# A change to a kernel

A Trainium2 kernel in raw Bass. Each change is traced through the code before it is run; then its result is given, and at the end why.

## The inputs

From the reference program:

~~~python
D_MODEL = 1024
BATCH = 1
SEQ = 2048
DEPTH = 1
CHUNK = 64
HEAD_DIM = 64
ROPE_THETA = 10000.0
NORM_EPS = 1e-6
NEG_INF = -1e30
A_Q_HEADS = 8
A_KV_HEADS = 2
A_GROUP = A_Q_HEADS // A_KV_HEADS
WINDOW = 128
A_BAND = WINDOW // CHUNK
B_HEADS = 8
B_PREV_CHUNKS = 8
B_BAND = B_PREV_CHUNKS + 1
REL_CLIP = 256
N_REL = 2 * REL_CLIP + 1
A_Q_W = A_Q_HEADS * HEAD_DIM
A_KV_W = A_KV_HEADS * HEAD_DIM
B_W = B_HEADS * HEAD_DIM
MIX_W = A_Q_W + B_W
D_IN = A_Q_W + 2 * A_KV_W + 3 * B_W
MEM_LEN = 256
X_HEADS = 4
X_HEAD_DIM = D_MODEL // X_HEADS
D_FF = -(-8 * D_MODEL // (3 * 256)) * 256
kernel_name = 'hymba_style_chunk_streaming_block'
_drawn_inputs = setup_inputs
def setup_inputs(seed: int = 0) -> dict:
    key = jax.random.key(seed)
    ks = jax.random.split(key, 24)
    f32 = jnp.float32
    def nrm(k, shape, scale):
        return jax.random.normal(k, shape, f32) * scale
    def gain(k, n):
        return 1.0 + 0.05 * jax.random.normal(k, (DEPTH, n), f32)
    x = jax.random.normal(ks[0], (BATCH, SEQ, D_MODEL), f32)
    mem = jax.random.normal(ks[1], (BATCH, MEM_LEN, D_MODEL), f32)
    offset = jax.random.randint(ks[2], (BATCH, 1), 0, 4096, dtype=jnp.int32)
    positions = (offset + jnp.arange(SEQ, dtype=jnp.int32)[None, :]).astype(jnp.int32)
    return {
        'x': x,
        'mem': mem,
        'positions': positions,
        'g_mix': gain(ks[3], D_MODEL),
        'w_in': nrm(ks[4], (DEPTH, D_MODEL, D_IN), D_MODEL ** -0.5),
        'b_in': nrm(ks[5], (DEPTH, D_IN), 0.02),
        'sinks': nrm(ks[6], (DEPTH, A_Q_HEADS), 0.5),
        'rel_bias': nrm(ks[7], (DEPTH, B_HEADS, N_REL), 0.1),
        'g_grp_a': gain(ks[8], A_Q_W),
        'g_grp_b': gain(ks[9], B_W),
        'w_out': nrm(ks[10], (DEPTH, MIX_W, D_MODEL), MIX_W ** -0.5),
        'g_cross': gain(ks[11], D_MODEL),
        'g_mem': gain(ks[12], D_MODEL),
        'w_cq': nrm(ks[13], (DEPTH, D_MODEL, D_MODEL), D_MODEL ** -0.5),
        'w_ckv': nrm(ks[14], (DEPTH, D_MODEL, 2 * D_MODEL), D_MODEL ** -0.5),
        'w_co': nrm(ks[15], (DEPTH, D_MODEL, D_MODEL), D_MODEL ** -0.5),
        'g_ffn': gain(ks[16], D_MODEL),
        'w_gate': nrm(ks[17], (DEPTH, D_MODEL, D_FF), D_MODEL ** -0.5),
        'w_up': nrm(ks[18], (DEPTH, D_MODEL, D_FF), D_MODEL ** -0.5),
        'w_down': nrm(ks[19], (DEPTH, D_FF, D_MODEL), D_FF ** -0.5),
        'g_final': 1.0 + 0.05 * jax.random.normal(ks[20], (D_MODEL,), f32),
    }
def setup_inputs(seed=0):
    import zlib
    import numpy as np
    out = dict(_drawn_inputs(seed))
    spreads = {}
    factors = {'sinks': 8.0, 'g_cross': 8.0, 'g_mem': 8.0, 'g_ffn': 8.0}
    for name, (base, spread) in spreads.items():
        noise = np.random.default_rng([zlib.crc32(name.encode()), seed]).standard_normal(out[name].shape)
        drawn = base * np.exp(spread * noise) if base else spread * noise
        out[name] = __import__('jax').numpy.asarray(drawn.astype(out[name].dtype))
    for name, factor in factors.items():
        out[name] = (out[name] * factor).astype(out[name].dtype)
    return out
~~~

## The kernel

This version passes the check below. Parts that the changes do not touch are left out, as marked.

~~~python
import math
from contextlib import ExitStack, nullcontext
import numpy as np
import concourse.bass as bass
from concourse import mybir
F32 = mybir.dt.float32
F32R = mybir.dt.float32r
I32 = mybir.dt.int32
ALU = mybir.AluOpType
ACT = mybir.ActivationFunctionType
AX = mybir.AxisListType
P = 128
D = 1024
SEQ = 2048
HALF = SEQ // 2
KT = D // P
NT = SEQ // P
HT = HALF // P
BANK = 512
# ... lines 20 to 29 left out
MEM = 256
MT = MEM // P
# ... lines 32 to 38 left out
def split3(pe, out, l_hi, l_lo, r_hi, r_lo, first, last):
    pe.matmul(out, l_hi, r_hi, start=first, stop=False)
    pe.matmul(out, l_hi, r_lo, start=False, stop=False)
    return pe.matmul(out, l_lo, r_hi, start=False, stop=last)
def raw(ap):
    return ap.bitcast(F32)
# ... lines 45 to 67 left out
class Norm:
    def __init__(self, room, groups=1, x=None):
        self.room = room
        self.groups = groups
        self.x = room.sb("x", [P, 2, D]) if x is None else x
        self.xn = room.sb("xn", [P, 2, D])
        self.gain = room.sb("gain", [P, D])
# ... lines 75 to 79 left out
        self.s_gain = room.sem("s_gain")
        self.s_x = [room.sem(f"s_x{j}") for j in range(2)]
# ... lines 82 to 87 left out
        self.s_lo = room.sem("s_turned_lo")
# ... lines 89 to 95 left out
    def start_dve(self, dve):
        dve.sem_inc(self.s_xn, RING)
        dve.sem_inc(self.s_lo, RING)
        dve.wait_ge(self.s_gain, 16)
    def start_pe(self, pe):
        pe.sem_inc(self.s_turned, 2 * RING)
    def act_square(self, act, n, j, use):
        x = self.x[:, j, :]
        if use is not None:
            act.wait_ge(self.s_x[j], 16 * use + 16)
        act.wait_ge(self.s_rs, free(n))
        act.wait_ge(self.s_turned, 2 * n + 2)
        w = D // self.groups
# ... lines 109 to 112 left out
    def pool_rsqrt(self, pool, n, j):
# ... lines 114 to 116 left out
        pool.tensor_scalar(self.ms[:, j, :], self.ss[:, j, :], float(self.groups) / D, EPS,
# ... lines 118 to 121 left out
    def dve_scale(self, dve, n, j):
# ... lines 123 to 125 left out
        w = D // self.groups
        for g in range(self.groups):
            cols = slice(g * w, (g + 1) * w)
            last = dve.scalar_tensor_tensor(self.xn[:, j, cols], x[:, cols], self.rs[:, j, g:g + 1],
                                            self.gain[:, cols], ALU.mult, ALU.mult)
        last.then_inc(self.s_xn, 1)
    def pe_turn(self, pe, ident, n, j):
        pe.wait_ge(self.s_xn, made(n))
        for b in range(2):
            pe.wait_ge(self.s_lo, 2 * n + b + 1)
# ... lines 136 to 144 left out
    def act_whole(self, act, n, b, out):
        act.wait_ge(self.s_turned, 2 * n + b + 1 + 2 * RING)
        act.activation(out, self.turned[b][:, :].rearrange("p (k t) -> p k t", k=4),
                       ACT.Copy).then_inc(self.s_lo, 1)
    def dve_lo(self, dve, n, b, out, hi):
        dve.wait_ge(self.s_hi, 2 * n + b + 1)
        dve.tensor_tensor(out, self.turned[b][:, :].rearrange("p (k t) -> p k t", k=4), raw(hi),
                          ALU.subtract).then_inc(self.s_lo, 1)
# ... lines 153 to 157 left out
def stage_tables(nc, positions, freq, rel_rev, cos_d, sin_d, ext_d, bias_d):
    with ExitStack() as ctx:
# ... lines 160 to 186 left out
        with nc.Block() as block:
            @block.sync
            def _(sp):
                sp.dma_start(pos_i[:, :], positions.to_broadcast([P, SEQ])).then_inc(s_in, 16)
                sp.dma_start(fr[:, :], freq).then_inc(s_in, 16)
                sp.dma_start(rel[:, :, :].rearrange("p h r -> p (h r)"),
                             rel_rev.rearrange("(a h) r -> a (h r)", a=1).to_broadcast([P, 8 * N_REL])
# ... lines 194 to 234 left out
            def _(pool):
                flat = (B_WIN * P - 1) - REL_CLIP
                pool.wait_ge(s_rel, 16)
                pool.tensor_scalar(ext[:, :, 0:flat], rel[:, :, 0:1].to_broadcast([P, 8, flat]), 8.0, 1.0,
# ... lines 239 to 250 left out
def stage_memory(nc, mem, g_mem, w_k, w_v, kx_d, vx_d):
    with ExitStack() as ctx:
        room = Room(nc, ctx, "mem")
        norm = Norm(room)
# ... lines 255 to 262 left out
        v_out = room.sb("v_out", [P, 2, MT, D], F32R)
# ... lines 264 to 267 left out
        s_lo = room.sem("s_w_lo")
# ... lines 269 to 276 left out
        def target(kind, m, t, part):
            if kind == "k":
                return k_out[:, part, m, :]
            return v_out[:, part, t, m * VW:(m + 1) * VW]
        with nc.Block() as block:
            @block.sync
            def _(sp):
                for j in range(MT):
                    sp.dma_start(norm.x[:, j, :], mem[j * P:(j + 1) * P, :]).then_inc(norm.s_x[j], 16)
                sp.dma_start(norm.gain[:, :], g_mem.to_broadcast([P, D])).then_inc(norm.s_gain, 16)
                for n, (kind, m, w) in enumerate(items):
                    if n >= 3:
                        sp.wait_ge(s_lo, n - 2)
# ... lines 290 to 292 left out
                for part in range(2):
                    sp.dma_start(kx_d[part], raw(k_out[:, part, :, :].rearrange("p m t -> p (m t)"))).then_inc(s_out, 16)
                    sp.dma_start(vx_d[part], raw(v_out[:, part, :, :].rearrange("p t d -> p (t d)"))).then_inc(s_out, 16)
                sp.wait_ge(s_out, 64)
            @block.gpsimd
            def _(pool):
# ... lines 299 to 302 left out
                for n, (kind, m, w) in enumerate(items):
                    pool.wait_ge(s_hi, n + 1)
                    pool.tensor_tensor(w_lo[:, n % 2, 0:w], w_raw[:, n % 3, 0:w], raw(w_hi[:, n % 2, 0:w]),
                                       ALU.subtract).then_inc(s_lo, 1)
# ... lines 307 to 318 left out
            def _(dve):
# ... lines 320 to 335 left out
                for n, (kind, m, w) in enumerate(items):
                    for t in (range(1) if kind == "k" else range(MT)):
                        dve.wait_ge(s_ohi, a + 1)
                        dve.tensor_tensor(target(kind, m, t, 1), acc[a % 2][:, 0:VW],
                                          raw(target(kind, m, t, 0)), ALU.subtract).then_inc(s_olo, 1)
# ... lines 341 to 344 left out
            def _(pe):
# ... lines 346 to 349 left out
                pe.wait_ge(norm.s_lo, 2 * MT + RING)
                a = 0
                for n, (kind, m, w) in enumerate(items):
                    pe.wait_ge(s_lo, n + 1)
# ... lines 354 to 368 left out
def stage_qkv(nc, x, g_mix, w_qk, b_qk, w_v, b_v, cos_d, sin_d, qk_d, v_d):
    with ExitStack() as ctx:
        room = Room(nc, ctx, "qkv")
        norm = Norm(room)
# ... lines 373 to 411 left out
        with nc.Block() as block:
            @block.sync
            def _(sp):
                def load_x(hf, i, j):
                    n = hf * HT + i * 2 + j
                    sp.wait_ge(norm.s_xn, free(n))
                    sp.dma_start(norm.x[:, j, :], x[bass.ds(n * P, P), :]).then_inc(norm.s_x[j], 16)
# ... lines 419 to 423 left out
                sp.dma_start(norm.gain[:, :], g_mix.to_broadcast([P, D])).then_inc(norm.s_gain, 16)
                sp.dma_start(bias[:, :], b_qk).then_inc(s_const, 16)
                sp.dma_start(bias_v[:, :], b_v.to_broadcast([P, 2 * V_GROUP])).then_inc(s_const, 16)
# ... lines 427 to 439 left out
            def _(pool):
# ... lines 441 to 443 left out
                def split(n, j, use, used, w):
# ... lines 445 to 450 left out
                    pool.tensor_tensor(w_lo[:, j, 0:w], w_raw[:, j, 0:w], raw(w_hi[:, j, 0:w]),
# ... lines 452 to 466 left out
            def _(act):
# ... lines 468 to 474 left out
                def store(o, j, hi_at, lo_at, w):
                    act.wait_ge(s_ohi, o + 1)
                    act.dma_start(hi_at, raw(o_hi[:, j, 0:w])).then_inc(s_st[j], 16)
                    act.wait_ge(s_olo, made(o))
                    act.dma_start(lo_at, raw(o_lo[:, j, 0:w])).then_inc(s_st[j], 16)
                def qk_at(part, m, hf):
                    return qk_d[part, bass.ds(m, 1), :, bass.ds(hf * HALF, HALF)].rearrange("a p t -> p (a t)")
                with act.Fori(0, 2) as hf:
# ... lines 483 to 493 left out
                    for first, pairs, rotated in blocks():
                        with act.Fori(first, first + pairs) as i:
# ... lines 496 to 522 left out
            def _(dve):
# ... lines 524 to 530 left out
                def low(o, j, w):
                    dve.wait_ge(s_ohi, o + 1)
                    dve.tensor_tensor(o_lo[:, j, 0:w], y[:, j, 0:w], raw(o_hi[:, j, 0:w]),
                                      ALU.subtract).then_inc(s_olo, 1)
                with dve.Fori(0, 2) as hf:
# ... lines 536 to 543 left out
                    for first, pairs, rotated in blocks():
                        with dve.Fori(first, first + pairs) as i:
# ... lines 546 to 581 left out
            def _(pe):
# ... lines 583 to 585 left out
                with pe.Fori(0, 2) as hf:
# ... lines 587 to 589 left out
                    pe.wait_ge(norm.s_lo, hf * (2 * HT) + 2 * HT + RING)
# ... lines 591 to 615 left out
def stage_attention(nc, group, qk_d, v_d, mix_d, bias_d, sinks8):
# ... lines 617 to 644 left out
    with ExitStack() as ctx:
# ... lines 646 to 648 left out
        k_t = [room.sb(f"k{part}", [P, 2, kheads, SEQ], F32R) for part in range(2)]
# ... lines 650 to 696 left out
        with nc.Block() as block:
            @block.sync
            def _(sp):
                if is_a:
                    sp.dma_start(sink[:, :], sinks8.to_broadcast([P, 8])).then_inc(s_const, 16)
                with body(sp) as g:
                    for pp in range(pairs):
                        j = pp % 2
                        sp.wait_ge(s_o, g * NB + (pp - 1) * per_pair + EARLY)
                        for part in range(2):
                            half = slice(part * HD, (part + 1) * HD)
                            at = q0 + pp if is_a else bass.ds(q0 + g * pairs + pp, 1)
                            if is_a:
                                src = qk_d[part, at, :, :].rearrange("(h r) t -> r h t", h=2)
                            else:
                                src = qk_d[part, at, :, :].rearrange("a (h r) t -> r (a h) t", h=2)
                            sp.dma_start(raw(q_t[half, j, :, :]), src).then_inc(s_ld[j], 16)
                        for part in range(2):
                            for copy_at in (slice(0, HD), slice(HD, P)):
                                if is_a and pp % 2 == 0:
                                    kv = pp // 2
                                    sp.dma_start(raw(k_t[part][copy_at, kv, 0, :]),
                                                 qk_d[part, k0 + kv, 0:HD, :]).then_inc(s_ld[j], 16)
                                if not is_a:
                                    at = bass.ds(k0 + g * pairs + pp, 1)
                                    sp.dma_start(raw(k_t[part][copy_at, j, :, :]),
                                                 qk_d[part, at, :, :].rearrange("a (h r) t -> r (a h) t", h=2)
# ... lines 724 to 748 left out
            def _(act):
# ... lines 750 to 768 left out
                def store(g, pp):
# ... lines 770 to 772 left out
                    act.dma_start(mix_d[:, cols].rearrange("(i p) c -> p i c", p=P),
# ... lines 774 to 786 left out
            def _(dve):
# ... lines 788 to 797 left out
                def maxima(g, u):
# ... lines 799 to 829 left out
                    if is_a:
                        first = pp * 2
                        last = dve.tensor_tensor(below[:, u % 4, :], sink[:, first:first + 2], top[:, u % 4, :],
                                                 ALU.subtract)
                    last.then_inc(s_minus, 1)
                def divide(g, u):
# ... lines 836 to 851 left out
                    dve.tensor_tensor(at, sum_o[u % 2][:, 0:heads * HD].rearrange("p (h c) -> p h c", h=heads),
                                      share[:, u % 4, :].unsqueeze(2).to_broadcast([P, heads, HD]),
# ... lines 854 to 863 left out
            def _(pe):
# ... lines 865 to 868 left out
                def score(g, u):
# ... lines 870 to 877 left out
                    for x in range(heads):
                        qs = q_t[:, pp % 2, h + x, i * P:(i + 1) * P]
                        ks = (pp // 2, 0) if is_a else (pp % 2, h)
                        for a, b, bank in parts:
                            for part in range(2):
                                last = pe.matmul(sum_s[u % 2][:, x * BANK + bank:x * BANK + bank + b - a], qs,
                                                 k_t[part][:, ks[0], ks[1], key0 + a:key0 + b],
                                                 start=part == 0, stop=part == 1)
                    last.then_inc(s_s, 1)
                def turn(g, u):
                    pp, i, h = units[u]
                    n = g * NB + u
                    pe.wait_ge(s_exp, n + 1 + RING)
                    for piece in range(2):
                        if not blocks(i, piece):
                            continue
                        pe.wait_ge(s_copied[piece], pieces_before(g, u, piece) + EARLY)
                        for z, (x, y) in enumerate(blocks(i, piece)):
                            at = (x + 1) * win - tiles(i) + y
                            last = pe.transpose(turned[piece][:, z * P:(z + 1) * P],
                                                probs[:, u % 4, at * P:(at + 1) * P], ident[:, :])
                        last.then_inc(s_t[piece], 1)
                def values(g, u):
                    pp, i, h = units[u]
                    n = g * NB + u
                    for piece in range(2):
                        if blocks(i, piece):
                            pe.wait_ge(s_copied[piece], pieces_before(g, u + 1, piece) + EARLY)
                    pe.wait_ge(s_out, n + 3)
                    w = tiles(i)
                    vs = (pp // 2) if is_a else pp % 2
                    for x in range(heads):
                        cols = slice(0, HD) if is_a else slice(h * HD, (h + 1) * HD)
                        for y in range(w):
                            kt = i + 1 - w + y
                            at = slice((x * win + y) * P, (x * win + y + 1) * P)
                            last = pe.matmul(sum_o[u % 2][:, x * HD:(x + 1) * HD], turned_sb[:, u % 2, at],
                                             v_t[:, vs, kt, cols], start=y == 0, stop=y == w - 1)
                    last.then_inc(s_o, 1)
                with body(pe) as g:
                    for step in range(NB + 3):
                        if step < NB:
                            score(g, step)
                        if 2 <= step < NB + 2:
                            turn(g, step - 2)
                        if step >= 3:
                            values(g, step - 3)
class Resident:
    def __init__(self, room, name, weight, stage=None):
        self.weight = weight
        self.stage = room.sb(f"{name}_raw", [P, 2, D]) if stage is None else stage
        self.hi = room.sb(f"{name}_hi", [P, KT, D], F32R)
        self.lo = room.sb(f"{name}_lo", [P, KT, D], F32R)
# ... lines 931 to 938 stand in the diff
    def high(self, act):
        for k in range(KT):
            act.wait_ge(self.s_in[k % 2], 16 * (k // 2) + 16)
            act.activation(self.hi[:, k, :], self.stage[:, k % 2, :], ACT.Copy).then_inc(self.s_hi, 1)
    def low(self, dve):
        for k in range(KT):
            dve.wait_ge(self.s_hi, k + 1)
            dve.tensor_tensor(self.lo[:, k, :], self.stage[:, k % 2, :], raw(self.hi[:, k, :]),
                              ALU.subtract).then_inc(self.s_lo, 1)
def over_pairs(engine, pairs, body):
    with engine.Fori(0, pairs - 1) as i:
        body(i, True)
    body(pairs - 1, False)
def rows_of(tensor, n):
    return tensor[n * P:(n + 1) * P, :] if isinstance(n, int) else tensor[bass.ds(n * P, P), :]
def stage_mix(nc, mix_d, gain, x, w_out, x2_d):
    with ExitStack() as ctx:
        room = Room(nc, ctx, "mix")
        norm = Norm(room, groups=2)
        weight = Resident(room, "w", w_out)
        ident = room.sb("ident", [P, P])
        m_hi = room.sb("m_hi", [P, 2, KT, P], F32R)
        m_lo = room.sb("m_lo", [P, 2, KT, P], F32R)
        res = room.sb("res", [P, 2, D])
        out = room.sb("out", [P, 2, D])
        acc = [room.bank(f"acc{i}") for i in range(4)]
        s_ident = room.sem("s_ident")
        s_res = [room.sem(f"s_res{j}") for j in range(2)]
        s_acc = room.sem("s_acc")
        s_sum = room.sem("s_sum")
        s_st = [room.sem(f"s_st{j}") for j in range(2)]
        PAIRS = NT // 2
# ... lines 971 to 981 stand in the diff
                        if more:
                            sp.wait_ge(norm.s_xn, made(n))
                            sp.dma_start(norm.x[:, j, :], rows_of(mix_d, n + 2)).then_inc(norm.s_x[j], 16)
                        sp.wait_ge(s_sum, n * 2 + 2 + 4)
                        sp.dma_start(rows_of(x2_d, n), out[:, j, :]).then_inc(s_st[j], 16)
                        if more:
                            sp.dma_start(res[:, j, :], rows_of(x, n + 2)).then_inc(s_res[j], 16)
                over_pairs(sp, PAIRS, pair)
                for j in range(2):
                    sp.wait_ge(s_st[j], 16 * PAIRS + 16)
            @block.gpsimd
            def _(pool):
                make_identity(room, pool, ident, s_ident)
                norm.start_pool(pool)
                with pool.Fori(0, PAIRS) as i:
                    for j in range(2):
                        norm.pool_rsqrt(pool, i * 2 + j, j)
            @block.scalar
            def _(act):
                norm.start_act(act)
                def shape(n, j, use):
                    norm.act_square(act, n, j, use)
                    act.wait_ge(s_acc, n * 2 - 2 + 4)
                    for b in range(2):
                        norm.act_hi(act, n, b, m_hi[:, j, 4 * b:4 * b + 4, :])
                shape(0, 0, 0)
                weight.high(act)
                def pair(i, more):
                    shape(i * 2 + 1, 1, i)
                    if more:
                        shape(i * 2 + 2, 0, i + 1)
                over_pairs(act, PAIRS, pair)
            @block.vector
            def _(dve):
                norm.start_dve(dve)
                dve.sem_inc(s_sum, 4)
                for j in range(2):
                    dve.sem_inc(s_st[j], 16)
                def shape(n, j):
                    norm.dve_scale(dve, n, j)
                    for b in range(2):
                        norm.dve_lo(dve, n, b, m_lo[:, j, 4 * b:4 * b + 4, :], m_hi[:, j, 4 * b:4 * b + 4, :])
                shape(0, 0)
                weight.low(dve)
                def pair(i, more):
                    for j in range(2):
                        n = i * 2 + j
                        if more or j == 0:
                            shape(n + 1, (j + 1) % 2)
                        dve.wait_ge(s_res[j], 16 * i + 16)
                        dve.wait_ge(s_st[j], 16 * i + 16)
                        for b in range(2):
                            cols = slice(b * BANK, (b + 1) * BANK)
                            dve.wait_ge(s_acc, n * 2 + b + 1 + 4)
                            dve.tensor_tensor(out[:, j, cols], acc[j * 2 + b][:, :], res[:, j, cols],
# ... lines 1037 to 1039 left out
            def _(pe):
# ... lines 1041 to 1044 left out
                pe.wait_ge(weight.s_lo, KT)
                def pair(i, more):
                    for j in range(2):
                        n = i * 2 + j
                        pe.wait_ge(norm.s_lo, n * 2 + 2 + RING)
                        for b in range(2):
                            cols = slice(b * BANK, (b + 1) * BANK)
                            pe.wait_ge(s_sum, n * 2 + b + 1)
                            for k in range(KT):
                                last = split3(pe, acc[j * 2 + b][:, :], m_hi[:, j, k, :], m_lo[:, j, k, :],
                                              weight.hi[:, k, cols], weight.lo[:, k, cols],
# ... lines 1056 to 1060 left out
def stage_cross(nc, x2_d, g_cross, w_cq, kx_d, vx_d, o_d):
    with ExitStack() as ctx:
        room = Room(nc, ctx, "cross")
        norm = Norm(room)
        BT = BANK // P
        NBLK = SEQ // BANK
        UNITS = XH * BT
# ... lines 1068 to 1073 left out
        k_p = [room.sb(f"k{part}", [P, KT, MEM], F32R) for part in range(2)]
        v_p = [room.sb(f"v{part}", [P, MT, D], F32R) for part in range(2)]
# ... lines 1076 to 1081 left out
        weight = Resident(room, "w", w_cq, stage=o_p)
# ... lines 1083 to 1089 left out
        sum_o = [room.bank(f"sum_o{j}") for j in range(2)]
        s_ident = room.sem("s_ident")
        s_kv = room.sem("s_kv")
        s_s = room.sem("s_scores")
        s_max = room.sem("s_max")
        s_minus = room.sem("s_minus")
        s_exp = room.sem("s_exp")
        s_share = room.sem("s_share")
        s_p = room.sem("s_probs")
        s_t = room.sem("s_turned_p")
        s_thi = room.sem("s_turned_p_hi")
        s_tlo = room.sem("s_turned_p_lo")
        s_q = room.sem("s_q")
        s_qhi = room.sem("s_q_hi")
        s_qlo = room.sem("s_q_lo")
        s_o = room.sem("s_o")
        s_ohi = room.sem("s_o_hi")
        s_olo = room.sem("s_o_lo")
        s_st = [room.sem(f"s_st{j}") for j in range(2)]
        def events(more):
            order = []
            for u in range(UNITS):
                h, t = divmod(u, BT)
                order.append(("S", u))
                if more:
                    order += [("f", u)] * (u < BT) + [("g", u - 1)] * (1 <= u < BT + 1) \
                        + [("F", u - 2)] * (2 <= u < BT + 2) + [("Q", u - 6)] * (u >= 6)
                if u >= 2:
                    order.append(("T", u - 2))
                if h >= 1 and t == 2:
                    order.append(("O", h - 1))
            tail = [("T", UNITS - 2), ("Q", 10), ("T", UNITS - 1), ("Q", 11), ("Q", 12), ("O", XH - 1),
                    ("Q", 13), ("Q", 14), ("Q", 15)]
            return order + [e for e in tail if more or e[0] != "Q"]
        first = [(kind, t) for t in range(BT) for kind in "fgF"] + [("Q", x) for x in range(2 * KT)]
        def run(engine, do):
            for kind, x in first:
                if kind in do:
                    do[kind](-1, x)
            with engine.Fori(0, NBLK - 1) as b:
                for kind, x in events(True):
                    if kind in do:
                        do[kind](b, x)
            for kind, x in events(False):
                if kind in do:
                    do[kind](NBLK - 1, x)
        with nc.Block() as block:
            @block.sync
# ... lines 1138 to 1150 stand in the diff
                        sp.wait_ge(s_olo, made(c))
                        tok = slice(b * BANK, (b + 1) * BANK) if isinstance(b, int) else bass.ds(b * BANK, BANK)
                        sp.dma_start(o_d[0, h * DT + d, :, tok], raw(o_hi[:, d, :])).then_inc(s_st[d], 16)
                        sp.dma_start(o_d[1, h * DT + d, :, tok], raw(o_lo[:, d, :])).then_inc(s_st[d], 16)
                run(sp, {"f": load, "O": store})
                for d in range(DT):
                    sp.wait_ge(s_st[d], 32 * NBLK * XH + 32)
            @block.gpsimd
            def _(pool):
                make_identity(room, pool, ident, s_ident)
                norm.start_pool(pool)
                def square_root(b, t):
                    norm.pool_rsqrt(pool, b * BT + BT + t, t % 2)
                run(pool, {"f": square_root})
            @block.scalar
            def _(act):
                norm.start_act(act)
                act.sem_inc(s_exp, RING)
                for d in range(DT):
                    act.sem_inc(s_st[d], 32)
                weight.high(act)
                def square(b, t):
                    norm.act_square(act, b * BT + BT + t, t % 2, b * (BT // 2) + BT // 2 + t // 2)
                def block_high(b, t):
                    for c in range(2):
                        norm.act_hi(act, b * BT + BT + t, c, h_hi[:, 4 * c:4 * c + 4, t * P:(t + 1) * P])
                def exps(b, u):
                    n = b * UNITS + u
                    act.wait_ge(s_minus, n + 1)
                    act.wait_ge(s_t, n - 1 + RING)
                    act.activation(probs[:, u % 2, :], sum_s[u % 2][:, 0:MEM], ACT.Exp, bias=minus[:, u % 4:u % 4 + 1],
                                   scale=XD ** -0.5, accum_out=total[:, u % 4:u % 4 + 1]).then_inc(s_exp, 1)
                def probs_high(b, u):
                    h, t = divmod(u, BT)
                    act.wait_ge(s_o, b * KT + h * DT - DT + 4)
                    act.wait_ge(s_t, b * UNITS + u + 1 + RING)
                    act.activation(t_hi[:, h % 2, :, t * P:(t + 1) * P],
                                   turned[:, 0:MEM].rearrange("p (k t) -> p k t", k=MT), ACT.Copy).then_inc(s_thi, 1)
                def queries_high(b, x):
                    if x % 2 == 1:
                        m = x // 2
                        act.wait_ge(s_q, b * KT + KT + m + 1)
                        act.activation(q_hi[:, m, :], sum_q[:, :], ACT.Copy).then_inc(s_qhi, 1)
                def out_high(b, h):
                    for d in range(DT):
                        act.wait_ge(s_st[d], b * (32 * XH) + 32 * h + 32)
                        act.wait_ge(s_o, b * KT + h * DT + d + 1 + 4)
# ... lines 1198 to 1201 left out
            def _(dve):
# ... lines 1203 to 1206 left out
                weight.low(dve)
                def scale(b, t):
                    norm.dve_scale(dve, b * BT + BT + t, t % 2)
                def block_low(b, t):
                    tok = slice(t * P, (t + 1) * P)
                    for c in range(2):
                        norm.dve_lo(dve, b * BT + BT + t, c, h_lo[:, 4 * c:4 * c + 4, tok],
                                    h_hi[:, 4 * c:4 * c + 4, tok])
                def maxima(b, u):
                    n = b * UNITS + u
                    dve.wait_ge(s_s, n + 1)
                    dve.reduce_max(top[:, u % 4:u % 4 + 1], sum_s[u % 2][:, 0:MEM], axis=AX.X).then_inc(s_max, 1)
                    dve.wait_ge(s_max, n + 1)
                    dve.tensor_scalar(minus[:, u % 4:u % 4 + 1], top[:, u % 4:u % 4 + 1], -(XD ** -0.5), None,
                                      ALU.mult).then_inc(s_minus, 1)
                    if u >= 1:
                        divide(b, u - 1)
                def divide(b, u):
                    n = b * UNITS + u
                    dve.wait_ge(s_exp, n + 1 + RING)
                    dve.reciprocal(share[:, u % 4:u % 4 + 1], total[:, u % 4:u % 4 + 1]).then_inc(s_share, 1)
                    dve.wait_ge(s_share, n + 1)
                    dve.tensor_scalar(probs[:, u % 2, :], probs[:, u % 2, :], share[:, u % 4:u % 4 + 1], None,
                                      ALU.mult).then_inc(s_p, 1)
                def probs_low(b, u):
                    h, t = divmod(u, BT)
                    if u == UNITS - 2:
                        divide(b, UNITS - 1)
                    dve.wait_ge(s_thi, b * UNITS + u + 1)
                    tok = slice(t * P, (t + 1) * P)
                    dve.tensor_tensor(t_lo[:, h % 2, :, tok], turned[:, 0:MEM].rearrange("p (k t) -> p k t", k=MT),
                                      raw(t_hi[:, h % 2, :, tok]), ALU.subtract).then_inc(s_tlo, 1)
                def queries_low(b, x):
                    if x % 2 == 1:
                        m = x // 2
                        dve.wait_ge(s_qhi, b * KT + KT + m + 1)
                        dve.tensor_tensor(q_lo[:, m, :], sum_q[:, :], raw(q_hi[:, m, :]),
                                          ALU.subtract).then_inc(s_qlo, 1)
                def out_low(b, h):
                    for d in range(DT):
                        dve.wait_ge(s_ohi, b * KT + h * DT + d + 1)
                        dve.tensor_tensor(o_lo[:, d, :], sum_o[d][:, :], raw(o_hi[:, d, :]),
                                          ALU.subtract).then_inc(s_olo, 1)
                run(dve, {"g": scale, "F": block_low, "S": maxima, "T": probs_low, "Q": queries_low,
                          "O": out_low})
            @block.tensor
            def _(pe):
                norm.start_pe(pe)
                pe.sem_inc(s_t, RING)
                pe.sem_inc(s_o, 4)
                pe.wait_ge(s_ident, 2)
                pe.wait_ge(weight.s_lo, KT)
                pe.wait_ge(s_kv, 64)
                def turn_block(b, t):
                    norm.pe_turn(pe, ident[:, :], b * BT + BT + t, t % 2)
                def queries(b, x):
                    m, part = divmod(x, 2)
                    if x == 0:
                        pe.wait_ge(norm.s_lo, (b * BT + BT + BT) * 2 + RING)
                    if part == 0:
                        pe.wait_ge(s_qlo, b * KT + KT + m + 1)
                    for k in range(part * KT // 2, (part + 1) * KT // 2):
                        last = split3(pe, sum_q[:, :], weight.hi[:, k, m * P:(m + 1) * P],
                                      weight.lo[:, k, m * P:(m + 1) * P], h_hi[:, k, :], h_lo[:, k, :],
                                      k == 0, k == KT - 1)
                    if part == 1:
                        last.then_inc(s_q, 1)
                def score(b, u):
                    h, t = divmod(u, BT)
                    n = b * UNITS + u
                    if u % BT == 0:
                        pe.wait_ge(s_qlo, b * KT + (h + 1) * DT + 1)
                    pe.wait_ge(s_exp, n - 1 + RING)
                    for d in range(DT):
                        m = h * DT + d
                        tok = slice(t * P, (t + 1) * P)
                        last = split3(pe, sum_s[u % 2][:, 0:MEM], q_hi[:, m, tok], q_lo[:, m, tok],
                                      k_p[0][:, m, :], k_p[1][:, m, :], d == 0, d == DT - 1)
                    last.then_inc(s_s, 1)
                def turn(b, u):
                    n = b * UNITS + u
                    pe.wait_ge(s_p, n + 1)
                    pe.wait_ge(s_tlo, n + 1)
                    for k in range(MT):
                        last = pe.transpose(turned[:, k * P:(k + 1) * P], probs[:, u % 2, k * P:(k + 1) * P],
                                            ident[:, :])
                    last.then_inc(s_t, 1)
                def values(b, h):
                    pe.wait_ge(s_tlo, b * UNITS + (h + 1) * BT + 1)
                    for d in range(DT):
                        c = b * KT + h * DT + d
                        pe.wait_ge(s_olo, c + 1 - DT + RING)
                        dims = slice((h * DT + d) * P, (h * DT + d + 1) * P)
                        for k in range(MT):
                            last = split3(pe, sum_o[d][:, :], v_p[0][:, k, dims], v_p[1][:, k, dims],
                                          t_hi[:, h % 2, k, :], t_lo[:, h % 2, k, :], k == 0, k == MT - 1)
                        last.then_inc(s_o, 1)
                run(pe, {"F": turn_block, "Q": queries, "S": score, "T": turn, "O": values})
def stage_cross_out(nc, o_d, w_co, x2_d, g_ffn, x3_d, h_d):
    with ExitStack() as ctx:
        room = Room(nc, ctx, "xout")
        out = room.sb("out", [P, 2, D])
        norm = Norm(room, x=out)
        weight = Resident(room, "w", w_co)
        ident = room.sb("ident", [P, P])
        o_p = [room.sb(f"o{part}", [P, 2, KT, P], F32R) for part in range(2)]
        res = room.sb("res", [P, 2, D])
        h = room.sb("h", [P, 2, KT, P])
        acc = [room.bank(f"acc{i}") for i in range(4)]
        s_ident = room.sem("s_ident")
        s_o = [room.sem(f"s_o{j}") for j in range(2)]
        s_acc = room.sem("s_acc")
        s_sum = room.sem("s_sum")
        s_stx = [room.sem(f"s_stx{j}") for j in range(2)]
        s_sth = [room.sem(f"s_sth{j}") for j in range(2)]
        PAIRS = NT // 2
        with nc.Block() as block:
            @block.sync
            def _(sp):
                def load(n, j):
                    for part in range(2):
                        tok = slice(n * P, (n + 1) * P) if isinstance(n, int) else bass.ds(n * P, P)
                        sp.dma_start(raw(o_p[part][:, j, :, :]),
# ... lines 1330 to 1338 stand in the diff
                        tok = slice(n * P, (n + 1) * P) if isinstance(n, int) else bass.ds(n * P, P)
                        sp.wait_ge(s_sum, n * 2 + 2 + 4)
                        sp.dma_start(rows_of(x3_d, n), out[:, j, :]).then_inc(s_stx[j], 16)
                        if more:
                            load(n + 2, j)
                        sp.wait_ge(norm.s_lo, n * 2 + 2 + RING)
                        room.gate(sp)
                        sp.dma_start(h_d[:, :, tok].rearrange("k p t -> p k t"),
                                     h[:, j, :, :]).then_inc(s_sth[j], 16)
                over_pairs(sp, PAIRS, pair)
                for j in range(2):
                    sp.wait_ge(s_stx[j], 16 * PAIRS + 16)
                    sp.wait_ge(s_sth[j], 16 * PAIRS + 16)
            @block.gpsimd
            def _(pool):
                make_identity(room, pool, ident, s_ident)
                norm.start_pool(pool)
                with pool.Fori(0, PAIRS) as i:
                    for j in range(2):
                        norm.pool_rsqrt(pool, i * 2 + j, j)
            @block.scalar
            def _(act):
                norm.start_act(act)
                for j in range(2):
                    act.sem_inc(s_sth[j], 16)
                weight.high(act)
                with act.Fori(0, PAIRS) as i:
                    for j in range(2):
                        n = i * 2 + j
                        act.wait_ge(s_sum, n * 2 + 2 + 4)
                        norm.act_square(act, n, j, None)
                        act.wait_ge(s_sth[j], 16 * i + 16)
                        for b in range(2):
                            norm.act_whole(act, n, b, h[:, j, 4 * b:4 * b + 4, :])
            @block.vector
            def _(dve):
                norm.start_dve(dve)
                dve.sem_inc(s_sum, 4)
                for j in range(2):
                    dve.sem_inc(s_stx[j], 16)
                weight.low(dve)
                def total(i, j):
                    n = i * 2 + j
                    dve.wait_ge(s_o[j], i * 48 + 48)
                    dve.wait_ge(s_stx[j], 16 * i + 16)
                    for b in range(2):
                        cols = slice(b * BANK, (b + 1) * BANK)
                        dve.wait_ge(s_acc, n * 2 + b + 1 + 4)
                        dve.tensor_tensor(out[:, j, cols], acc[j * 2 + b][:, :], res[:, j, cols],
# ... lines 1388 to 1395 left out
            def _(pe):
# ... lines 1397 to 1399 left out
                pe.wait_ge(weight.s_lo, KT)
                def multiply(i, j, between):
                    n = i * 2 + j
                    pe.wait_ge(s_o[j], i * 48 + 48)
                    for b in range(2):
                        cols = slice(b * BANK, (b + 1) * BANK)
                        pe.wait_ge(s_sum, n * 2 + b + 1)
                        for k in range(KT):
                            last = split3(pe, acc[j * 2 + b][:, :], o_p[0][:, j, k, :], o_p[1][:, j, k, :],
                                          weight.hi[:, k, cols], weight.lo[:, k, cols], k == 0, k == KT - 1)
# ... lines 1410 to 1420 left out
def stage_ffn(nc, h_d, x3_d, w_gate, w_up, w_down, g_final, out_d):
    with ExitStack() as ctx:
# ... lines 1423 to 1425 left out
        h_p = [room.sb(f"h{part}", [P, KT, HALF], F32R) for part in range(2)]
        h_raw = room.sb("h_raw", [P, 2, HALF])
        y = room.sb("y", [P, HT, D])
        kinds = ("gate", "up", "down")
        w_raw = {c: room.sb(f"{c}_raw", [P, D]) for c in kinds}
        w_hi = {c: room.sb(f"{c}_hi", [P, 2, D], F32R) for c in kinds}
        w_lo = {c: room.sb(f"{c}_lo", [P, 2, D], F32R) for c in kinds}
# ... lines 1433 to 1436 left out
        gain = room.sb("gain", [P, D])
# ... lines 1438 to 1448 left out
        s_gain = room.sem("s_gain")
# ... lines 1450 to 1465 left out
        with nc.Block() as block:
            @block.sync
            def _(sp):
                def load(c, F, f):
                    sp.wait_ge(s_wlo[c], F + 1)
                    w = source[c][f] if isinstance(f, int) else \
                        source[c][bass.ds(f, 1), :, :].rearrange("a p c -> p (a c)")
                    sp.dma_start(w_raw[c][:, :], w).then_inc(s_w[c], 16)
                sp.dma_start(gain[:, :], g_final.to_broadcast([P, D])).then_inc(s_gain, 16)
# ... lines 1475 to 1489 left out
                for hf in range(2):
                    for k in range(KT):
                        sp.wait_ge(s_hlo, hf * KT + k + 1)
                        sp.dma_start(h_raw[:, k % 2, :], h_d[k, :, hf * HALF:(hf + 1) * HALF]).then_inc(s_h[k % 2], 16)
                        if k == 1:
                            for c in kinds:
                                load(c, hf * FT, 0)
                    for c in kinds:
                        load(c, hf * FT + 1, 1)
# ... lines 1499 to 1503 left out
                    with sp.Fori(2, FT) as f:
                        for c in kinds:
                            load(c, hf * FT + f, f)
                finish(1, lambda t: None)
            @block.gpsimd
            def _(pool):
# ... lines 1510 to 1512 left out
                def split(F, j):
                    for c in kinds:
# ... lines 1515 to 1519 left out
                        if not isinstance(F, int):
# ... lines 1521 to 1524 left out
                        pool.tensor_tensor(w_lo[c][:, j, :], w_raw[c][:, :], raw(w_hi[c][:, j, :]),
                                           ALU.subtract).then_inc(s_wlo[c], 1)
                def factors(hf):
                    pool.wait_ge(s_ss, hf * HT + HT + 1)
                    pool.tensor_scalar(ms[:, :], ss[:, :], 1.0 / D, EPS, ALU.mult, ALU.add).then_inc(s_rs, 1)
# ... lines 1530 to 1571 left out
            def _(dve):
# ... lines 1573 to 1576 left out
                dve.wait_ge(s_gain, 16)
# ... lines 1578 to 1582 left out
                def low(F, j, b):
                    dve.wait_ge(s_ahi, F * BLK + b + 1)
                    cols = slice(b * BANK, (b + 1) * BANK)
                    dve.tensor_tensor(a_lo[:, j, cols], a[:, b, :], raw(a_hi[:, j, cols]),
# ... lines 1587 to 1605 left out
                def h_low(hf, k):
                    dve.wait_ge(s_hhi, hf * KT + k + 1)
                    dve.tensor_tensor(h_p[1][:, k, :], h_raw[:, k % 2, :], raw(h_p[0][:, k, :]),
# ... lines 1609 to 1611 left out
                for hf in range(2):
# ... lines 1613 to 1626 left out
                    for t in range(HT):
                        dve.scalar_tensor_tensor(y[:, t, :], y[:, t, :], rs[:, t:t + 1], gain[:, :],
# ... lines 1629 to 1676 left out
def build(nc, a, out):
# ... lines 1678 to 1682 left out
    kx_d, vx_d = scratch("kx_d", [2, P, KT * MEM]), scratch("vx_d", [2, P, MT * D])
    qk_d = scratch("qk_d", [2, N_QK, P, SEQ])
    v_d = scratch("v_d", [SEQ, 2 * V_GROUP])
    mix_d, x2_d, x3_d = (scratch(n, [SEQ, D]) for n in ("mix_d", "x2_d", "x3_d"))
    o_d, h_d = scratch("o_d", [2, KT, P, SEQ]), scratch("h_d", [KT, P, SEQ])
    stage_tables(nc, a["positions"], a["freq"], a["rel_rev"], cos_d, sin_d, ext_d, bias_d)
    stage_memory(nc, a["mem"], a["g_mem"], a["w_xk"], a["w_xv"], kx_d, vx_d)
    stage_qkv(nc, a["x"], a["g_mix"], a["w_qk"], a["b_qk"], a["w_v"], a["b_v"], cos_d, sin_d, qk_d, v_d)
    stage_attention(nc, "a", qk_d, v_d, mix_d, None, a["sinks"])
    stage_attention(nc, "b", qk_d, v_d, mix_d, bias_d, None)
    stage_mix(nc, mix_d, a["g_grp"], a["x"], a["w_out"], x2_d)
    stage_cross(nc, x2_d, a["g_cross"], a["w_cq"], kx_d, vx_d, o_d)
# ... lines 1695 to 1700 left out
def kernel(**inputs):
# ... lines 1702 to 1714 left out
    arrays = {
# ... lines 1716 to 1721 left out
        "w_out": a["w_out"][0].reshape(KT, P, D), "g_cross": a["g_cross"], "g_mem": a["g_mem"],
        "w_cq": a["w_cq"][0].reshape(KT, P, D), "w_xk": by_tile(a["w_ckv"][0][:, :D], P),
        "w_xv": by_tile(a["w_ckv"][0][:, D:], 256), "w_co": a["w_co"][0].reshape(KT, P, D),
        "g_ffn": a["g_ffn"], "w_gate": by_tile(a["w_gate"][0], P), "w_up": by_tile(a["w_up"][0], P),
        "w_down": a["w_down"][0].reshape(FT, P, D), "g_final": a["g_final"][None],
# ... lines 1727 to 1731 left out
    out = nc.dram_tensor("out", (SEQ, D), F32, kind="ExternalOutput").ap()
    build(nc, aps, out)
    r = run_bass_kernel_spmd(nc, [{f"in_{n}": v for n, v in arrays.items()}], core_ids=[0])
    return r.results[0]["out"].reshape(1, SEQ, D)
~~~

## The check

Each version is built for the chip and then run in the instruction-level simulator with its race detector on. The run must end, and the outputs must be finite and agree with the reference within bounds. A version can fail by a data race, a semaphore race, a deadlock, NaN or inf, wrong values, a read of memory that it has not written, or a refusal by the build. The simulator fills memory that was never written with NaN and refuses most reads of bytes that still belong to an earlier tile.

## Change 1, to the kernel above

~~~diff
--- before.py
+++ after.py
@@ -931,8 +931,10 @@
         self.s_in = [room.sem(f"s_{name}_in{j}") for j in range(2)]
         self.s_hi = room.sem(f"s_{name}_hi")
         self.s_lo = room.sem(f"s_{name}_lo")
-    def load(self, sp):
+    def load(self, sp, also=lambda: None):
         for k in range(KT):
+            if k == 2:
+                also()
             if k >= 2:
                 sp.wait_ge(self.s_lo, k - 1)
             sp.dma_start(self.stage[:, k % 2, :], self.weight[k]).then_inc(self.s_in[k % 2], 16)
@@ -971,11 +973,13 @@
         with nc.Block() as block:
             @block.sync
             def _(sp):
-                sp.dma_start(norm.gain[:, :], gain.to_broadcast([P, D])).then_inc(norm.s_gain, 16)
-                for j in range(2):
-                    sp.dma_start(norm.x[:, j, :], rows_of(mix_d, j)).then_inc(norm.s_x[j], 16)
-                    sp.dma_start(res[:, j, :], rows_of(x, j)).then_inc(s_res[j], 16)
-                weight.load(sp)
+                def first():
+                    sp.dma_start(norm.gain[:, :], gain.to_broadcast([P, D])).then_inc(norm.s_gain, 16)
+                    for j in range(2):
+                        sp.dma_start(norm.x[:, j, :], rows_of(mix_d, j)).then_inc(norm.s_x[j], 16)
+                    for j in range(2):
+                        sp.dma_start(res[:, j, :], rows_of(x, j)).then_inc(s_res[j], 16)
+                weight.load(sp, first)
                 def pair(i, more):
                     for j in range(2):
                         n = i * 2 + j
@@ -1138,13 +1142,16 @@
             def _(sp):
                 sp.dma_start(norm.gain[:, :], g_cross.to_broadcast([P, D])).then_inc(norm.s_gain, 16)
                 weight.load(sp)
-                for part in range(2):
-                    sp.dma_start(raw(k_p[part][:, :, :].rearrange("p k t -> p (k t)")), kx_d[part]).then_inc(s_kv, 16)
-                    sp.dma_start(raw(v_p[part][:, :, :].rearrange("p k t -> p (k t)")), vx_d[part]).then_inc(s_kv, 16)
                 def load(b, t):
                     n = b * BT + BT + t
                     sp.wait_ge(norm.s_xn, free(n))
                     sp.dma_start(norm.x[:, t % 2, :], rows_of(x2_d, n)).then_inc(norm.s_x[t % 2], 16)
+                    if (isinstance(b, int), t) == (True, BT - 1):
+                        for part in range(2):
+                            sp.dma_start(raw(k_p[part][:, :, :].rearrange("p k t -> p (k t)")),
+                                         kx_d[part]).then_inc(s_kv, 16)
+                            sp.dma_start(raw(v_p[part][:, :, :].rearrange("p k t -> p (k t)")),
+                                         vx_d[part]).then_inc(s_kv, 16)
                 def store(b, h):
                     for d in range(DT):
                         c = b * KT + h * DT + d
@@ -1330,9 +1337,8 @@
                                      o_d[part, :, :, tok].rearrange("k p t -> p k t")).then_inc(s_o[j], 16)
                     sp.dma_start(res[:, j, :], rows_of(x2_d, n)).then_inc(s_o[j], 16)
                 sp.dma_start(norm.gain[:, :], g_ffn.to_broadcast([P, D])).then_inc(norm.s_gain, 16)
-                for j in range(2):
-                    load(j, j)
-                weight.load(sp)
+                weight.load(sp, lambda: load(0, 0))
+                load(1, 1)
                 def pair(i, more):
                     for j in range(2):
                         n = i * 2 + j
~~~

### Trace

1. The hunks in order.
 - `Resident.load` gains `also`, called at `k == 2`, before `sp.wait_ge(self.s_lo, 1)`. It touches `stage`, `s_in`, `s_lo`.
 - `stage_mix`, SP: the gain, `norm.x` and `res` loads move into `first()`, passed as `also`. It touches `s_gain`, `s_x[j]`, `s_res[j]`.
 - `stage_cross`, SP: the four loads of `k_p` and `v_p` (each +16 on `s_kv`) move from just after `weight.load(sp)` into `load(b, t)`, under `(isinstance(b, int), t) == (True, BT - 1)`.
 - `stage_cross_out`, SP: `load(0, 0)` becomes `also`, and `load(1, 1)` follows the weight load. It touches `o_p`, `res`, `s_o[j]`.

2. `Resident.load`, by hand. k=0 and k=1 issue into slots 0 and 1 with no wait. At k=2 `also()` runs, then SP waits `s_lo >= 1`, the completed low part of k=0, then refills slot 0. At k=7 it waits `s_lo >= 6`, so slot 1 is free of k=5. ACT's `high` waits `16 * (k // 2) + 16` on `s_in[k % 2]`, so each parity's count is untouched by what `also` issues. The default `lambda: None` leaves `stage_cross` with its old weight sequence.

3. Does `stage_mix` lock, since `first()` now comes after two weight loads? ACT begins with `shape(0, 0, 0)`, which waits `s_x[0] >= 16`, before `weight.high(act)`. DVE begins with `dve.wait_ge(self.s_gain, 16)` and `shape(0, 0)`, before `weight.low(dve)`. SP's first wait inside `load` is `s_lo >= 1`, which needs both. But `also()` stands above that wait, so gain, x and res have been issued by then without any wait in front. The call `if k == 2: also()` preceding `if k >= 2:` closes it.

4. Counts in `stage_mix`: `s_x[j]` still gets 16 for tile j before `pair` adds its own under `made(n)`; `s_res[j]` gets one 16 before `pair` adds the next. The order of the loads changes, not the number per semaphore. PE's `weight.s_lo` wait of 8 is met once SP finishes its loop. This hunk holds on the printed lines.

5. `stage_cross_out`: `load(0, 0)` writes `o_p` slot 0 and `res` slot 0, and adds 48 to `s_o[0]`; `load(1, 1)` does the same for slot 1 after the last weight load. DVE's `start_dve` waits for the gain, which SP issues before `weight.load`. `weight.high` and `weight.low` need only the stage loads. The first consumers wait `i * 48 + 48` on `s_o[j]`. No engine needed by the weight loop waits for `s_o[1]` before it: ACT runs `weight.high(act)` and DVE `weight.low(dve)` ahead of their tile loops. Nothing is locked here.

6. `stage_cross`: how often do the key and value loads run? `BT = 512 // 128 = 4`, and `first` is f0 g0 F0 f1 g1 F1 f2 g2 F2 f3 g3 F3, then the Q items. `run` calls these with `b = -1`, an int, so f3 meets the condition once. Inside `Fori` b is a loop value, not a Python int, and `events(False)` contains no "f". So `s_kv` reaches 4 × 16 = 64 once, as `pe.wait_ge(s_kv, 64)` wants. The count is right; what stands before it is the question.

7. What must SP pass before those loads? In the prologue it runs `load(-1, 0)` to `load(-1, 3)`, with n = 0, 1, 2, 3, and each first does `sp.wait_ge(norm.s_xn, free(n))`. The definition of `free` is left out. Its printed uses settle its meaning: `start_dve` raises `s_xn` by RING, each `dve_scale` adds 1, and x has two slots. `pe_turn` waits `s_lo >= 2 * n + b + 1` with `s_lo` preset to RING and two turned banks, which fits RING = 2. A refill of slot 1 for n=3 needs tile 1's scale done: 2 + 2 = 4 on `s_xn`. For n=2 it is 3, tile 0's scale.

8. Does tile 0's scale come without PE? ACT: `act_square` for n=0 waits `s_turned >= 2`, and `start_pe` presets 2 × RING = 4 before PE's waits. Pool's rsqrt and DVE's `scale(-1, 0)` follow. `s_xn` goes from 2 to 3, so SP gets through n=2 and then stands at n=3, needing 4.

9. Does tile 1's scale come without PE? DVE is printed with `"g": scale, "F": block_low`, so its order is g0, F0, g1. F0 is `block_low(-1, 0)`, whose `dve_lo` waits `self.s_hi >= 1`. That increment comes from ACT's `act_hi` for tile 0, called by `block_high`. Its body is left out, but it evacuates `turned`, as `act_whole` does, after PE's transpose: `act_whole` waits `2 * n + b + 1 + 2 * RING`, i.e. 5, on `s_turned`, while the preset is 4.

10. Can PE turn tile 0? The printed PE block is `norm.start_pe(pe)`, the presets of `s_t` and `s_o`, `s_ident >= 2`, `weight.s_lo >= KT`, then `pe.wait_ge(s_kv, 64)`, and only then `run(pe, {"F": turn_block, ...})`. The diff does not touch this. Weights finish, since ACT and DVE do `high` and `low` before `run`. At `s_kv` PE sees 0 of 64, because all four DMAs lie behind SP's n=3 wait.

11. The cycle: PE waits for `s_kv = 64`, from SP; SP waits at `load(-1, 3)` for tile 1's scale, from DVE; DVE waits in `block_low(-1, 0)` for `s_hi`, from ACT; ACT's high part of tile 0 needs PE's transpose of tile 0. A possible escape would be a skip over a waiting instruction on an engine. The Trainium skill's architecture page gives each engine its own instruction stream, synchronised only through semaphores, and DVE's F0 is ahead of g1 in its stream. Nothing else printed raises `s_kv`. Before the change the loads preceded the f events, so PE could always start.

12. Could step 7's count be off by one and let n=3 through on tile 0 alone? Then SP would overwrite x slot 1 before tile 1's scale read it; `free` serves the same purpose in `stage_qkv`'s `load_x`. The passing version needs the count of 4, so the escape fails.

13. Forecast: the mix and cross-out hunks hold. The cross hunk puts the key and value loads behind a wait that PE's own `s_kv` gate prevents from being met, on every schedule and with no race before it. The program is expected to stop with SP, PE, ACT and DVE of the cross stage waiting on each other.

Verdict before the run: it deadlocks (chance of passing: 3 in 100).

### Result

The version deadlocked.

~~~text
DeadlockException: Deadlock detected!
simulate(): machine quiescent with 9 timeline(s) still parked — deadlock:
  Core 0: SP waits for DVE, DVE waits for ACT, ACT waits for PE, PE waits for SP.
  The program has branches, so an instruction said to be still to come may never run.
  Core 0: SP is stuck at I-9850 (DMACopy, kernel.py:1148): cross_s_xn (Sem107) is 3 and must be >= 4. DVE I-10651 (TensorScalarPtr, kernel.py:129) would add 1, but comes 3 instructions after I-10646, where DVE is stuck; 6 more instructions would add to it.
  Core 0: DVE is stuck at I-10646 (TensorTensor, kernel.py:151): cross_s_turned_hi (Sem109) is 0 and must be >= 1. ACT I-10144 (Activation, kernel.py:143) would add 1, but ACT is stuck at it; 15 more instructions would add to it.
  Core 0: ACT is stuck at I-10144 (Activation, kernel.py:143): cross_s_turned (Sem108) is 4 and must be >= 5. PE I-11214 (Matmult, kernel.py:138) would add 1, but comes 4 instructions after I-11210, where PE is stuck; 15 more instructions would add to it.
  Core 0: PE is stuck at I-11210 (EventSemaphore, just before kernel.py:138): cross_s_kv (Sem117) is 0 and must be >= 64. SP I-9851 (DMACopy, kernel.py:1151) would add 16, but comes 1 instruction after I-9850, where SP is stuck; 3 more instructions would add to it.
  Core 0: PL is stuck at I-10056 (Even
~~~

## Trying a fix

Step 11 found this cycle: SP at `cross_s_xn` 3 of 4, DVE at `cross_s_turned_hi` 0 of 1, ACT at `cross_s_turned` 4 of 5, PE at `cross_s_kv` 0 of 64. PE's wait must move to its first use, in `score`; the message is cut at PL.

~~~diff
--- before.py
+++ after.py
@@ -1264,5 +1264,4 @@
                 pe.wait_ge(s_ident, 2)
                 pe.wait_ge(weight.s_lo, KT)
-                pe.wait_ge(s_kv, 64)
                 def turn_block(b, t):
                     norm.pe_turn(pe, ident[:, :], b * BT + BT + t, t % 2)
@@ -1284,4 +1283,6 @@
                     if u % BT == 0:
                         pe.wait_ge(s_qlo, b * KT + (h + 1) * DT + 1)
+                    if u == 0:
+                        pe.wait_ge(s_kv, 64)
                     pe.wait_ge(s_exp, n - 1 + RING)
                     for d in range(DT):
~~~

PE can now turn the first block before the keys and values arrive, so SP passes n=3 and issues the four loads. `score` at u = 0 precedes every read of `k_p` and `v_p`. Inside the loop the wait repeats, but `s_kv` stays at 64 and nothing adds to it later. The remaining risk is a fault in `stage_cross_out`, which had not been reached; by steps 2 and 5 its counts hold. Chance of passing: 93 in 100.

The patched version passed the check.

The run confirms that the patched version ends with values in bounds; it was not run on a chip. The patch cures the fault and keeps every load where the change put it. The try's "PE's wait must move" is too strong: the wait could stay if SP issued the loads at `t == BT - 2`, since SP had passed n=2. No hunk was tested alone.

## Why change 1 failed

The rule: each engine has its own stream, as the Trainium skill's architecture page says, and meets its waits in order, so an increment that stands behind a wait cannot help to meet that wait. Before the change the key and value loads stood ahead of SP's refills of `norm.x`, so PE's early wait depended on nothing that PE itself had to produce.

On a chip the same semaphore waits would hang too; this is no checker objection (not run).

The trace in hindsight. The forecast was right. Step 10 decided it, and steps 8 to 10 gave the counts that the message shows. Steps 7 and 9 rested on the left-out bodies of `free` and `act_hi`, inferred from printed uses; the message's values agree with both. Step 12's doubt about the count is settled by SP needing 4. Steps 3 to 5, on the other two stages, are borne out in their outcome by the patched version, which leaves those hunks unchanged. Step 4 goes too far in saying that the `stage_mix` hunk holds on the printed lines: DVE's `shape(0, 0)`, ahead of `weight.low(dve)`, waits through `s_hi` for PE's transpose of tile 0, so PE must make that transpose before `pe.wait_ge(weight.s_lo, KT)`, and the lines of PE in front of that wait are left out. That wait of 8 is also not met by the end of SP's loop alone, since SP's last wait is for 6 and ACT and DVE must still finish the last two weight tiles.

To carry over. When a load is moved behind a wait on its own queue, follow that wait back through every engine to see whether any of them stands, earlier in its stream, at a wait for that load.
